# A change to a kernel

A Trainium2 kernel in raw Bass. Each change is traced through the code before it is run; then its result is given, and at the end why.

## The inputs

From the reference program:

~~~python
D_MODEL = 1024
BATCH = 1
SEQ = 256
DEPTH = 1
M_HEADS = 4
M_HEAD_DIM = 128
M_WIDTH = M_HEADS * M_HEAD_DIM
M_CONV = 4
M_CHUNK = 64
A_HEADS = 8
A_HEAD_DIM = 64
A_WIDTH = A_HEADS * A_HEAD_DIM
MOBA_BLOCK = 256
MOBA_TOPK = 3
Q_BLOCK = 64
ROPE_THETA = 10000.0
D_FF = ((8 * D_MODEL + 3 * 256 - 1) // (3 * 256)) * 256
N_MOD = 6
IN_SPLITS = (M_WIDTH, M_WIDTH, M_WIDTH, M_WIDTH, M_HEADS, M_HEADS, A_WIDTH, A_WIDTH, A_WIDTH, D_MODEL, D_MODEL)
D_IN = 4 * M_WIDTH + 2 * M_HEADS + 3 * A_WIDTH + 2 * D_MODEL
F_GATE_OFFSET = 4 * M_WIDTH + M_HEADS
RMS_EPS = 1e-6
DEPTH_2 = 2
N_MEM = 256
EPS = 1e-6
A_WIDTH_2 = 512
CONV_WIDTH = 3
POOL_WINDOWS = (2, 4, 8, 16)
POOL_GROUP = 128
B_WIDTH = 512
C_HEADS = 8
C_LATENT = 128
C_HEAD_DIM = 64
IDX_HEADS = 8
IDX_DIM = 64
DSA_TOPK_MAX = 256
Q_BLOCK_2 = 128
REL_BUCKETS = 32
REL_MAX_DIST = 128
D_HEADS = 4
D_KEY = 128
D_VAL = 128
CHUNK = 64
X_HEADS = 4
X_HEAD_DIM = 256
N_KEYS = 128
N_EXPERTS = 16384
PEER_HEADS = 8
PEER_TOPK = 16
def setup_inputs(seed=0):
    out = dict(first_inputs(seed))
    for name, value in second_inputs(seed + 1).items():
        if name != "x":
            out[name + "_2"] = value
    return out
def setup_inputs(seed=0):
    import zlib
    import numpy as np
    out = dict(_drawn_inputs(seed))
    spreads = {}
    factors = {'norm1_g': 7.333,
     'norm2_g': 4.44,
     'conv_b': 8.0,
     'm_norm_g': 7.896,
     'even_pool_scale_2': 3.864,
     'odd_kv_norm_2': 8.0,
     'odd_hg_norm_2': 8.0,
     'mem_norm_2': 8.0,
     'xattn_norm_2': 8.0,
     'peer_norm_2': 5.382,
     'final_norm_2': 2.826}
    for name, (base, spread) in spreads.items():
        noise = np.random.default_rng([zlib.crc32(name.encode()), seed]).standard_normal(out[name].shape)
        drawn = base * np.exp(spread * noise) if base else spread * noise
        out[name] = jnp.asarray(drawn.astype(out[name].dtype))
    for name, factor in factors.items():
        out[name] = (out[name] * factor).astype(out[name].dtype)
    return out
~~~

## The kernel

This version passes the check below. Parts that the changes do not touch are left out, as marked.

~~~python
from contextlib import ExitStack
import numpy as np
import concourse.bass as bass
from concourse import mybir
ALU = mybir.AluOpType
ACT = mybir.ActivationFunctionType
AXX = mybir.AxisListType.X
F32 = mybir.dt.float32
U32 = mybir.dt.uint32
I32 = mybir.dt.int32
F32R = mybir.dt.float32r
P = 128
S = 256
# ... lines 14 to 19 left out
REMOVED = -3e38
# ... lines 21 to 24 left out
CH, CR, CDH = 8, 128, 64
# ... lines 26 to 30 left out
PH, NK, PK = 8, 128, 16
SEL = PH * PK
# ... lines 33 to 38 left out
GROUPS = SEL // GROUP
DIAGS = 8
LEAD = 2
CHAINS = [(l, t) for l in range(2) for t in range(2)]
# ... lines 43 to 47 left out
for _n, _w in (("c", 8), ("mod1_b", 16), ("norm1", 8), ("b_qk", 8), ("conv_w", 32), ("conv_b", 8), ("even_conv", 12), ("pool_scale", 4)):
    COLS[_n] = (sum(w for _, w in COLS.values()), _w)
NCOL = sum(w for _, w in COLS.values())
CONST = {}
for _n, _w in (("ident", P), ("flip", P), ("ones", P), ("causal", 2 * S), ("tri", P), ("freq", 32), ("iota", 16)):
    CONST[_n] = (sum(w for _, w in CONST.values()), _w)
NCONST = sum(w for _, w in CONST.values())
SMALL = {}
for _n, _w in (("gates", KD * 8), ("pool_w", 4 * P), ("w_uv", CH * CDH)):
    SMALL[_n] = (sum(w for _, w in SMALL.values()), _w)
NSMALL = sum(w for _, w in SMALL.values())
ROWS = {}
for _n, _w in (("ada_b", 6 * D), ("gate_b", 8), ("b_n", 5 * BLK), ("b_g", 2 * D), ("m_norm", MW), ("gamma", 2 * 512),
               ("kv_norm", CR), ("hg_norm", 512), ("norm", 11 * D)):
    ROWS[_n] = (sum(w for _, w in ROWS.values()), _w)
NMASK = 2 + (len(LEVELS) - 1) * 2
class Plan:
    def __init__(self):
        self.first, self.fills, self.banks, self.former = {}, [], [], []
        self.marks, self.taken = 0, {"vector": 0, "scalar": 0}
        self.at, self.held, self.filled_last = 0, set(), {}
    def add(self, stage, n=1, taker="vector", marks=None, hold=False):
        self.first[stage] = len(self.fills), self.marks
# ... lines 71 to 83 left out
    def release(self, stage):
        first = self.first[stage][0]
        for n in (first, first + 1):
# ... lines 87 to 89 left out
    def mark(self, stage, i=0):
        return self.fills[self.first[stage][0] + i][0]
    def bank(self, stage, i=0):
        return self.banks[self.first[stage][0] + i]
    def before(self, stage, i=0):
        n = self.former[self.first[stage][0] + i]
        return None if n is None else self.fills[n][1:]
    def took(self, stage, i=0):
        return self.fills[self.first[stage][0] + i][1:]
def head_of(slot):
    return slot // 4 * 4 + slot % 2 * 2 + slot // 2 % 2
def place_of(slot, size):
    h = head_of(slot)
    return h // 2, slice(h % 2 * size, (h % 2 + 1) * size)
# ... lines 104 to 114 left out
def chain(p, c, t):
# ... lines 116 to 147 left out
    for n in range(PH // 2):
        p.add(f"p_q{n}.{c}", taker="scalar")
        p.add(f"p_s{n}.{c}", taker="scalar")
def joint(p):
# ... lines 152 to 163 left out
    for n in range(1, PH // 2):
# ... lines 165 to 173 left out
def make_plan():
# ... lines 175 to 213 left out
    for c in (2, 3):
        chain(p, c, CHAINS[c][1])
# ... lines 216 to 219 left out
def tiles_in_order():
# ... lines 221 to 230 left out
    for c in (2, 3):
# ... lines 232 to 234 left out
        t += [(f"p_q{n}.{c}", 0) for n in range(PH // 2)]
# ... lines 236 to 245 left out
def build(nc, io):
# ... lines 247 to 252 left out
    with ExitStack() as ctx:
        def sb(name, shape, dt=F32):
            return ctx.enter_context(nc.sbuf_tensor(name, shape, dt))
        def sem(name):
            return ctx.enter_context(nc.semaphore(name))
        X = sb("X", [P, NT, D])
# ... lines 259 to 273 left out
        arena = sb("arena", [P, 24576])
        banks = ctx.enter_context(nc.psum_tensor("banks", [P, 8, 512], F32))
        bias_scratch = nc.dram_tensor("bias_scratch", [8, 2 * S], F32).ap()
        def area(at, *shape):
            n = int(np.prod(shape))
            v = arena[:, at:at + n]
            if len(shape) == 1:
                return v
            names = "abc"[:len(shape)]
            return v.rearrange(f"p ({' '.join(names)}) -> p {' '.join(names)}", **dict(zip(names[1:], shape[1:])))
        def stat(at, *shape):
            n = int(np.prod(shape))
            v = st[:, at:at + n]
            if len(shape) == 1:
                return v
            names = "abc"[:len(shape)]
            return v.rearrange(f"p ({' '.join(names)}) -> p {' '.join(names)}", **dict(zip(names[1:], shape[1:])))
# ... lines 291 to 324 left out
        p_g = area(3072, NT, SEL)
        p_half, p_tanh, p_w = (area(3328 + SEL * i, SEL) for i in range(3))
# ... lines 327 to 331 left out
        p_act = area(24192, SEL)
        p_poly = area(24320, SEL)
        p_top = area(24448, PH, PK)
        p_eid = sb("p_eid", [P, NT, SEL], U32)
        p_idx = sb("p_idx", [P, 4, PK], U32)
        p_pos = sb("p_pos", [P, 2, PK], U32)
        p_bits = sb("p_bits", [P, 2, 2 * PK], U32)
        p_cand = sb("p_cand", [P, 2 * PK * PK])
        p_ab = sb("p_ab", [P, 2, 2 * PK])
        p_i12 = sb("p_i12", [P, 2, 2 * PK])
        lists = named_cols(small, SMALL, "pool_w").rearrange("p (a b k) -> p a b k", a=2, k=PK)
        p_v16, p_i16 = lists[:, 0], lists[:, 1]
        p_keys = [area(3712, 16, NK), area(7696, 16, NK)]
        p_work = [area(9856, 512), area(12816, 512)]
# ... lines 346 to 350 left out
        j_s = [[area(at, 4, NK) for at in (5760, 6272, 6784, 7296)], [area(at, 4, NK) for at in (10368, 10880, 13440, 13952)]]
        x_qT, x_PT, x_probs = area(9744, 8, P), area(10768, 4, NT, P), area(11792, 2, 512)
        p_qT, p_s = area(13840, 4, P), [area(at, 4, NK) for at in (9744, 10256, 10768, 16400)]
# ... lines 354 to 394 left out
        def S_(name):
            if name not in named:
                named[name] = sem(name)
            return named[name]
        class Steps:
# ... lines 400 to 406 left out
            def overlap(self, ins):
                n = self.count[id(self.own)] = self.count.get(id(self.own), 0) + 1
                ins.then_inc(self.own, 1)
                if n > 1:
                    self.eng.wait_ge(self.own, n - 1)
# ... lines 412 to 422 left out
        def after(eng, stage, i=0):
# ... lines 424 to 426 left out
        for n, (stage, i) in enumerate(tiles):
# ... lines 428 to 430 left out
            last = plan.first["down"][1] + i + 1 if stage == "down" else plan.mark(stage, i)
# ... lines 432 to 442 left out
            slot, turn = (PARTS * n + part) % RAW_RING, (PARTS * n + part) // RAW_RING
            eng.wait_ge(part_landed[slot], 16 * (turn + 1))
            return W[:, slot, :]
        def parts_before(n):
            return PARTS * split.index(n)
        def row_of(c, j):
            n = c * SEL + j
            return n, n % RING, n // RING
        def on_vector(n):
            return n % GROUP == 1 and n % SEL // GROUP in ADDED_IN[n // SEL]
        def added(n):
            return sum(on_vector(m) for m in range(n))
        gain_loads = [(7, 1), (8, 0), (9, 1), (7, 0), (8, 1), (9, 0), (10, 1)]
        gain_turn = {}
        for m, (_, slot) in enumerate(gain_loads):
# ... lines 458 to 463 stand in the diff
        @block.sync
        def _(sp):
            def row(dst, name, at=0, n=None):
                a, w = ROWS[name]
                n = n or w
                return sp.dma_start(dst, io["rows"][0:1, a + at:a + at + n].to_broadcast([P, n]))
            def next_gain(m, read):
                sp.wait_ge(S_("h_ready"), read)
                n, slot = gain_loads[m]
                row(gain[:, slot, :], "norm", n * D, D).then_inc(S_(f"late_gain_in{slot}"), 16)
            def load_keys(l):
                sp.dma_start(p_keys[l].rearrange("p a b -> p (a b)"), io["keys"][l]).then_inc(S_("keys_in"), 16)
            def load_masks(c):
                sp.wait_ge(pe_filled, plan.mark(f"p_s3.{c - 1}"))
                sp.wait_ge(S_("lists_ready"), PH)
                sp.dma_start(h_mask.rearrange("p a b -> p (a b)"), io["masks"]).then_inc(S_("masks_in"), 16)
            def tables(stage, i):
# ... lines 481 to 486 left out
                elif stage == "o_ik.2":
                    sp.wait_ge(S_("lists_ready"), PH)
# ... lines 489 to 497 left out
                elif i == 0 and stage in ("o_ql.2", "o_ql.3"):
# ... lines 499 to 501 left out
                    src = bass.AP(tensor=bias_scratch.tensor, offset=P * (1 - c % 2), ap=[[1, P], [2 * S, 8], [1, S]])
                    sp.dma_start(hankel.rearrange("p (h s) -> p h s", h=8), src).then_inc(S_("hankel_in"), 16)
# ... lines 504 to 533 left out
        def _(po):
            def row(dst, name, at=0, n=None):
                a, w = ROWS[name]
                n = n or w
                return po.dma_start(dst, io["rows"][0:1, a + at:a + at + n].to_broadcast([P, n]))
            po.dma_start(rel_sb[:], io["rel_bias"]).then_inc(S_("rel_in"), 16)
            po.dma_start(onehot, io["onehot"]).then_inc(S_("onehot_in"), 16)
            po.dma_start(pos_i[:], io["pos"]).then_inc(S_("pos_in"), 16)
            po.wait_ge(S_("h0T_split"), 2)
            po.dma_start(small[:], io["small"]).then_inc(S_("small_in"), 16)
            row(b_rows, "gate_b", 0, 8 + 5 * BLK).then_inc(S_("b_rows_in"), 16)
            after(po, "bias_rows")
            po.dma_start(bias_scratch, rb_sb).then_inc(S_("scratch_written"), 16)
# ... lines 547 to 550 left out
            def low(stage, i=None):
                first = tile_no[stage]
                count = sum(st == stage for st, _ in tiles) if i is None else 1
                for n in range(first + (i or 0), first + (i or 0) + count):
                    assert parts_before(n) == lows[0]
                    for part in range(PARTS):
                        slot = lows[0] % SPLIT_RING
                        lows[0] += 1
                        po.wait_ge(S_("hi_made"), lows[0])
                        po.tensor_tensor(W_lo[:, slot, :], W[:, (PARTS * n + part) % RAW_RING, :],
                                         W_hi[:, slot, :].bitcast(F32), ALU.subtract).then_inc(S_("lo_made"), 1)
            low("z_qk")
            low("z_n")
            po.wait_ge(S_("m_row_free"), 1)
            row(m_row, "m_norm").then_inc(S_("m_row_in"), 16)
            def load_gain(n):
                po.wait_ge(S_("h_ready"), NT * (n - 1))
                row(gain[:, n % 2, :], "norm", n * D, D).then_inc(S_(f"gain_in{n % 2}"), 16)
            po.wait_ge(pe_filled, plan.mark("ada11"))
# ... lines 570 to 573 left out
            po.wait_ge(pe_filled, plan.mark("merge", 15))
            po.dma_start(mem_in, io["mem"].rearrange("b (t p) d -> p (b t) d", p=P)).then_inc(S_("mem_in"), 16)
# ... lines 576 to 578 left out
            for i in range(1, NF // 2):
                low(f"ff_u{i}")
                if i == 5:
                    load_gain(4)
            low("down")
            po.wait_ge(pe_filled, plan.mark("down", 3))
            po.dma_start(e_mat.rearrange("p a b -> p (a b)"), io["pool_mat"]).then_inc(S_("mat_in"), 16)
            low("x_k0")
            low("x_v0")
            load_gain(5)
            low("e_pv")
            load_gain(6)
            low("e_u")
            low("e_c")
            low("e_b")
            low("x_q")
# ... lines 595 to 602 stand in the diff
                        po.wait_ge(rows_done, n - RING + 1 - added(n - RING + 1))
                    po.indirect_dma_start(rows[slot], None, io[f"uv{l}"],
                                          bass.IndirectOffsetOnAxis(ap=p_eid[:, t, j:j + 1], axis=0))\
                        .then_inc(row_landed[slot], 16)
        @block.tensor
        def _(pe):
            def claim(stage, i=0):
                b = plan.before(stage, i)
                if b:
                    pe.wait_ge(took[b[0]], b[1])
                return banks[:, plan.bank(stage, i), :]
            def busy(stage, n):
                bank = claim(stage)
                at, width = CONST["causal"]
                for _ in range(n):
                    pe.matmul(bank, ident, const[:, at:at + width], start=True, stop=True)
# ... lines 619 to 649 left out
            def cols_at(c, n):
                return slice(c, c + n)
# ... lines 652 to 664 left out
            def two_blocks(stage, i, c):
                return (stage, i, [(cols_at(b * S, S), cols_at(c + b * P, P), slice(0, S), True) for b in range(2)])
# ... lines 667 to 669 left out
            def natural(stage, n_tiles, act=None, first=None, at=0):
                first = tile_no[stage] if first is None else first
                for n in range(n_tiles):
                    product(first + n, [(stage, at + 2 * n + t, [(slice(0, BLK), slice(0, BLK), cols_at(t * P, P), False)])
# ... lines 674 to 699 left out
            def weighted(stage, i, t, heads, PT, values, width, n_keys, last, slot=lambda h: h):
                after(pe, last)
                bank = claim(stage, i)
                for j, h in enumerate(heads):
                    for s in range(n_keys(t)):
                        mm = pe.matmul(bank[:, j * width:(j + 1) * width], PT[:, slot(h), s, t * P:(t + 1) * P],
                                       values(h, s),
# ... lines 707 to 709 left out
            def weigh(g):
                c = at[0]
                for j in range(g * GROUP, (g + 1) * GROUP):
# ... lines 713 to 717 left out
                    for b in range(2):
                        mm = pe.matmul(banks[:, plan.bank(f"p_v{c}", b), :], diag[:, m % DIAGS, :],
                                       rows[slot][:, D + b * BLK:D + (b + 1) * BLK], start=j == 0, stop=j == SEL - 1)
# ... lines 721 to 751 left out
            wide = [(slice(0, BLK), slice(0, BLK), False)]
# ... lines 753 to 833 left out
            for p in range(2):
                bank = claim(f"m_g{p}")
                for h in range(2):
                    for t in range(NT):
                        g = gcol[:, t, 2 * p + h:2 * p + h + 1]
                        mm = pe.transpose(bank[:, h * S + t * P:h * S + (t + 1) * P], g.to_broadcast([P, P]), ident)
# ... lines 840 to 868 left out
            for c in range(2):
                n = tile_no["merge"] + 3 * c
                natural("merge", 2, first=n, at=8 * c)
# ... lines 872 to 941 left out
            for n in range(2):
                fills = [("e_out", 2 * n + t, [(slice(0, BLK), slice(0, BLK), cols_at(t * P, P), False)]) for t in range(NT)]
# ... lines 944 to 947 left out
            def odd(c, t):
                kt = t + 1
                turn_norm(c, 7, t)
                dense(f"o_ik.{c}", 0, [(slice(0, P + 8), slice(0, P + 8), False), (cols_at(S, P), cols_at(P + 8, P), True)])
# ... lines 952 to 988 left out
                for hd in range(HH):
                    d = slice(hd * P, (hd + 1) * P)
# ... lines 991 to 1229 left out
        def _(act):
# ... lines 1231 to 1249 left out
            def high_S(src, b):
                act.activation(HT_hi[:, b:b + src.shape[1], :], src, ACT.Copy).then_inc(S_("hT_hi"), 1)
# ... lines 1252 to 1270 left out
            def leave(name, u, p, t, PT, n_keys):
                bank = filled(act, f"{name}_t{u}")
                kt = n_keys(t)
                src = bank.rearrange("p (h s t) -> p h s t", h=2, s=NT)[:, :, 0:kt, :]
# ... lines 1275 to 1296 left out
            def top_exp(c, n):
                w = p_g[:, CHAINS[c][1], 2 * PK * n:2 * PK * (n + 1)]
                act.wait_ge(S_("top_ready"), (PH // 2) * c + n + 1)
# ... lines 1300 to 1311 left out
            def take(out, stage, i=0, cut=None, scale=None):
                bank = filled(act, stage, i)
                src = bank if cut is None else bank[:, cut]
                if len(out.shape) == 3:
                    src = src.rearrange("p (a b) -> p a b", a=out.shape[1])
# ... lines 1317 to 1397 left out
            for i in range(6):
                act.wait_ge(pe_filled, plan.mark(f"ff_u{NF // 2 - 1}") if i < 2 else plan.first["down"][1] + i - 1)
# ... lines 1400 to 1407 left out
            for b in range(2):
                act.wait_ge(pe_filled, plan.first["down"][1] + 5 + b)
# ... lines 1410 to 1432 left out
            def odd(c, t):
# ... lines 1434 to 1466 left out
                act.wait_ge(S_("lists_ready"), (PH // 2) * c - t)
# ... lines 1468 to 1478 left out
                for u in range(4):
# ... lines 1480 to 1482 left out
                    src = bank.rearrange("p (h s) -> p h s", h=2)[:, :, 0:kt * P]
# ... lines 1484 to 1499 left out
                for u in range(4):
                    bank = filled(act, f"o{c}_t{u}")
                    src = bank.rearrange("p (h s t) -> p h s t", h=2, s=NT)[:, :, 0:kt, :]
# ... lines 1503 to 1544 left out
            def cross_turned(c, p, out):
                bank = filled(act, f"x_t.{c}", p)
                src = bank.rearrange("p (h s t) -> p h s t", h=2, s=NT)
# ... lines 1548 to 1628 left out
        def _(v):
            step = Steps(v, "vector_step", "vector")
            def tt(out, a, b, op, signal=None):
                step(v.tensor_tensor(out, a, b, op), signal)
            def ts(out, a, s1, op0, s2=None, op1=None, signal=None):
                step(v.tensor_scalar(out, a, s1, s2, op0, op1) if op1 else v.tensor_scalar(out, a, s1, None, op0), signal)
            def stt(out, a, s, b, op0, op1, signal=None, accum=None):
                step(v.scalar_tensor_tensor(out=out, in0=a, scalar=s, in1=b, op0=op0, op1=op1, accum_out=accum), signal)
# ... lines 1637 to 1667 left out
            def split_T(stage):
                for i in range(4):
# ... lines 1670 to 1674 left out
                    step.free(v.tensor_tensor(HT_lo[p], bank, HT_hi[p].bitcast(F32), ALU.subtract), stage, i, wait=(i == 3))
# ... lines 1676 to 1680 left out
            def take_blocks(stage, n, dst, scale=None, first=0):
                for i in range(first, first + n):
# ... lines 1683 to 1685 left out
                    step.free(ins, stage, i, wait=(i == first + n - 1))
            def softmax_max(name, units, mask, scale, between={}):
                for u, (p, t) in enumerate(units):
# ... lines 1689 to 1694 left out
                    else:
                        ins = v.tensor_tensor(out, bank, mask(t).unsqueeze(1).to_broadcast([P, 2, S]), ALU.add)
# ... lines 1697 to 1750 left out
            tt(stat(448, 2 * KD), stat(448, 2 * KD), named_cols(cols, COLS, "mod1_b"), ALU.add)
            stt(scale, scale, 1.0, named_cols(cols, COLS, "norm1"), ALU.add, ALU.mult)
            def modulated(i):
                g, t = i // 2, i % 2
                bank = filled(v, "T0", i)
                for j in range(4):
# ... lines 1757 to 1759 left out
                    if j < 3:
                        step.overlap(ins)
                    else:
                        step.free(ins, "T0", i)
            def split_h0(i):
                g, t = i // 2, i % 2
                p = (slice(None), slice(4 * g, 4 * g + 4), slice(t * P, (t + 1) * P))
                splits[0] += 1
                v.wait_ge(S_("hT_hi"), splits[0])
                step(v.tensor_tensor(HT_lo[p], h0T[p], HT_hi[p].bitcast(F32), ALU.subtract), "h0T_split")
# ... lines 1770 to 1777 left out
            step(v.tensor_copy(c_rep, stat(620, 8).unsqueeze(2).to_broadcast([P, KD, P])), "c_ready")
# ... lines 1779 to 1793 left out
            step.free(v.tensor_tensor(gates, bank[:, 0:16].rearrange("p (t g) -> p t g", t=NT),
                                      b_rows[:, 0:8].unsqueeze(1).to_broadcast([P, NT, 8]), ALU.add), "z_gate")
            absf = stat(32, NT, 4)
            stt(absf, gates[:, :, 4:8], -1.0, gates[:, :, 4:8], ALU.mult, ALU.max, "absf_ready")
            cw, cb = named_cols(cols, COLS, "conv_w"), named_cols(cols, COLS, "conv_b")
            for b0 in range(0, 8, 2):
                for j in range(4):
                    for b in (b0, b0 + 1):
                        if j == 0:
                            step.overlap(v.tensor_scalar(qkT[:, b, :], qk_raw[:, b, 0:S], cw[:, b:b + 1], cb[:, b:b + 1],
                                                         ALU.mult, ALU.add))
                        else:
                            step.overlap(v.scalar_tensor_tensor(
# ... lines 1807 to 1818 left out
            ts(turns, turns, 12582912.0, ALU.subtract)
            for c in TWO_PI:
                stt(ang, turns, -c, ang, ALU.mult, ALU.add)
            ts(sc[:, 0, :, :], ang, 3.1415925, ALU.min, -3.1415925, ALU.max)
            stt(ang, ang, -1.0, ang, ALU.mult, ALU.max)
            ts(sc[:, 1, :, :], ang, -1.0, ALU.mult, float(np.float32(np.pi / 2)), ALU.add, signal="angle_ready")
            def rotate():
                v.wait_ge(S_("sincos_ready"), 1)
                for t in range(NT):
                    x = Z[:, t, AQ:AQ + 2 * AW].rearrange("p (h a d) -> p h a d", a=2, d=32)
                    tmp = [rope_t[:, j, :].rearrange("p (h d) -> p h d", d=32) for j in range(4)]
                    sin, cos = (sc[:, j, t, :].unsqueeze(1).to_broadcast([P, 16, 32]) for j in range(2))
                    x1, x2 = x[:, :, 0, :], x[:, :, 1, :]
                    for j, (a, b) in enumerate(((x1, cos), (x2, sin), (x2, cos), (x1, sin))):
                        tt(tmp[j], a, b, ALU.mult)
                    tt(x1, tmp[0], tmp[1], ALU.subtract)
                    tt(x2, tmp[2], tmp[3], ALU.add, "rope_done" if t else None)
# ... lines 1836 to 1845 left out
            stt(lf, gates[:, :, 4:8], 0.0, absf, ALU.min, ALU.subtract, "logf_ready")
            bank = filled(v, "m_cum")
            step.free(v.tensor_copy(cum, bank[:, 0:8].rearrange("p (t g) -> p t g", t=NT)), "m_cum")
            tt(gcol, gates[:, :, 0:4], cum, ALU.subtract, "g_ready")
# ... lines 1850 to 1856 left out
            def m_log(u):
                p, t = m_units[u]
                w = scrA[:, u % 2, :].rearrange("p (h s) -> p h s", h=2)
                tt(w, g_row[:, p, :].rearrange("p (h s) -> p h s", h=2),
                   causal[:, t, :].unsqueeze(1).to_broadcast([P, 2, S]), ALU.add)
                step(v.tensor_reduce(stat(616, 2), w, AXX, ALU.max))
# ... lines 1863 to 1865 left out
            for u, (p, t) in enumerate(m_units):
# ... lines 1867 to 1872 left out
                for h in range(2):
                    c = slice(h * S, (h + 1) * S)
                    ins = v.scalar_tensor_tensor(out=probs[:, u % 2, c], in0=bank[:, c], scalar=MDH ** -0.5,
# ... lines 1876 to 1890 left out
            tt(floor, cum, negM, ALU.subtract, "m_stab_ready")
            stt(den, den, -1.0, den, ALU.mult, ALU.max)
            v.wait_ge(S_("m_floor_ready"), 1)
            tt(den, den, floor, ALU.max)
# ... lines 1895 to 1897 left out
            for t in range(NT):
                bank = filled(v, "m_pv", t)
                step.free(v.tensor_tensor(hm[:, t, :].rearrange("p (h d) -> p h d", h=MH),
                                          bank.rearrange("p (h d) -> p h d", h=MH),
                                          den[:, t, :].unsqueeze(2).to_broadcast([P, MH, MDH]), ALU.mult), "m_pv", t)
# ... lines 1903 to 1906 left out
            for t in range(NT):
                x = hm[:, t, :]
                tt(x.rearrange("p (h d) -> p h d", h=MH), x.rearrange("p (h d) -> p h d", h=MH),
                   stat(104, NT, 4)[:, t, :].unsqueeze(2).to_broadcast([P, MH, MDH]), ALU.mult)
                tt(x, x, m_row, ALU.mult)
                tt(Z[:, t, MO:MO + MW], x, Z[:, t, MO:MO + MW], ALU.mult)
            a_units = [(p, t) for p in range(4) for t in range(NT)]
            softmax_max("a", a_units, lambda t: causal[:, t, :], ADH ** -0.5, ADA_IN_A)
            stt(mod[:, 4, :], mod[:, 4, :], 1.0, gain_of(1), ALU.add, ALU.mult)
# ... lines 1916 to 1922 left out
            for c in range(2):
# ... lines 1924 to 1928 left out
                for t in range(NT):
# ... lines 1930 to 1934 left out
                    tt(h, sg[:, t, :], sg[:, 2 + t, :], ALU.add, "merged_ready")
# ... lines 1936 to 1965 left out
            for i in range(2):
                b = slice(2 * i, 2 * i + 2)
                step.free(v.tensor_tensor(e_cu[:, b, 2:], filled(v, "e_c", i).rearrange("p (b t) -> p b t", b=2), e_u[:, b, :],
                                          ALU.mult), "e_c", i)
            for b in range(4):
                y = e_y[:, b, :]
                ts(y, e_cu[:, b, 0:S], ec[:, b:b + 1], ALU.mult)
                for j in (1, 2):
                    stt(y, e_cu[:, b, j:j + S], ec[:, 4 * j + b:4 * j + b + 1], y, ALU.mult, ALU.add)
# ... lines 1975 to 1984 left out
            for i in range(2):
                b = slice(2 * i, 2 * i + 2)
# ... lines 1987 to 1992 left out
            def dots(g):
                c = at[0]
                l, t = CHAINS[c]
# ... lines 1996 to 2002 left out
                e = slice(g * GROUP, (g + 1) * GROUP)
                a = p_act[:, e]
                step.overlap(v.scalar_tensor_tensor(out=p_half[:, e], in0=a, scalar=0.5, in1=p_g[:, t, e], op0=ALU.mult,
                                                    op1=ALU.mult))
                stt(p_poly[:, e], a, 0.044715, a, ALU.mult, ALU.mult)
                stt(p_poly[:, e], p_poly[:, e], 1.0, a, ALU.add, ALU.mult, "dots_ready")
                if g and on_vector(row_of(c, g * GROUP - 1)[0]):
# ... lines 2010 to 2012 left out
                    stt(X[:, t, :], rows[slot][:, D:2 * D], p_w[:, j:j + 1], X[:, t, :], ALU.mult, ALU.add, "row_added")
                work = p_work[CHAINS[min(c + 1, 3)][0]]
                if g - 3 in HEADS_AT[c]:
                    top_gates(*HEADS_AT[c][g - 3])
                if g - 1 in HEADS_AT[c]:
                    top_keys(*HEADS_AT[c][g - 1], work)
                if g in LISTS_AT[c]:
                    top_lists(*LISTS_AT[c][g])
                if g + 1 in HEADS_AT[c]:
                    top_heads(*HEADS_AT[c][g + 1], work)
# ... lines 2023 to 2033 left out
            def add_rows(c):
                t = CHAINS[c][1]
                v.wait_ge(rows_done, (c + 1) * SEL - added((c + 1) * SEL))
# ... lines 2037 to 2039 left out
            def norm1(c, n, t, signal="h_ready"):
# ... lines 2041 to 2048 left out
                stt(H[:, t, :], X[:, t, :], stat(608 + t, 1), g, ALU.mult, ALU.mult, signal)
# ... lines 2050 to 2052 left out
            def odd(c, t):
# ... lines 2054 to 2058 left out
                stt(h_tmp[:, 0, :], o_c[:, t, 0:P], 1.0, o_c[:, t, 0:P], ALU.mult, ALU.mult, accum=stat(288, 1))
                rstd(stat(288, 1), stat(290, 1), CR)
                v.wait_ge(S_("odd_in"), 48)
                stt(o_c[:, t, 0:P], o_c[:, t, 0:P], stat(290, 1), kv_row, ALU.mult, ALU.mult, "ckv_ready")
                top = h_x.rearrange("p a b -> p (a b)")
                if c == 2:
                    tt(top, lb_row[:, 0, :], lb_row[:, 1, :], ALU.max)
                    tt(lb_row[:, 0, :], lb_row[:, 0, :], top, ALU.subtract)
                    tt(lb_row[:, 1, :], lb_row[:, 1, :], top, ALU.subtract, "lb_diff")
                feed(2)
                if c == 2:
                    v.wait_ge(S_("lb_exp"), 1)
                    tt(top, lb_row[:, 0, :], lb_row[:, 1, :], ALU.add)
                    step(v.reciprocal(top, top))
                    tt(lb_row[:, 0, :], lb_row[:, 0, :], top, ALU.mult)
# ... lines 2074 to 2076 left out
                tt(h_f, h_f, lb_row[:, 1, :], ALU.mult)
                tt(h_f, h_f, lb_row[:, 0, :], ALU.add)
# ... lines 2079 to 2085 left out
                def scores(n):
                    bank = filled(v, f"h_s{n}.{c}").rearrange("p (h t) -> p h t", h=HH)
                    m = h_mask[:, 2 * n + 1, :].unsqueeze(1).to_broadcast([P, HH, P])
                    step.free(v.tensor_tensor(h_sc if n == 1 else h_tmp, bank, m, ALU.mult), f"h_s{n}.{c}")
                    if n > 1:
                        tt(h_sc, h_sc, h_tmp, ALU.add)
                for n in range(len(LEVELS)):
                    after(v, f"h_d{n}.{c}")
                    if n == 0 and t == 0:
                        tt(h_K0, h_kT, h_E[0], ALU.mult, "level_ready")
                    elif n == 0:
                        tt(h_E[0], h_qT, h_E[0], ALU.mult, "level_ready")
                    else:
                        tt(h_KE[n % 2], h_kT, h_E[n % 3], ALU.mult)
                        tt(h_E[n % 3], h_qT, h_E[n % 3], ALU.mult, "level_ready")
# ... lines 2101 to 2105 left out
                step.free(v.tensor_tensor(h_tmp, bank, ident.unsqueeze(1).to_broadcast([P, HH, P]), ALU.mult), f"h_diag.{c}")
                tt(h_sc, h_sc, h_tmp, ALU.add, "hscores_ready")
                feed(2)
                ts(o_iw, o_c[:, t, P:P + 8], IH ** -0.5, ALU.mult)
                score, work, mask = o_score[:, 0:n_keys], o_work[:, 0:n_keys], o_mask[:, 0:n_keys]
                for u in range(4):
                    after(v, f"idx.{c}", u)
                    for h in range(2):
# ... lines 2114 to 2117 left out
                        else:
                            stt(score, rel, o_iw[:, hd:hd + 1], score, ALU.mult, ALU.add, "rel_used" if h else None)
                tt(work, score, causal[:, t, 0:n_keys], ALU.add)
                feed()
                for r in range(TOPK // 8):
                    step(v.max(stat(464, 8), work))
                    step(v.match_replace(work, stat(464, 8), work, REMOVED))
                    if r == 3:
                        feed()
                ts(work, work, REMOVED / 2, ALU.is_gt, NEG, ALU.mult)
                tt(mask, work, causal[:, t, 0:n_keys], ALU.add)
# ... lines 2129 to 2131 left out
                tt(h_tmp.rearrange("p a b -> p (a b)"), h_o, h_o, ALU.mult)
                step(v.tensor_reduce(sq, h_tmp, AXX, ALU.add))
                rstd(sq, stat(304, 4), P)
                by_head = h_o.rearrange("p (h d) -> p h d", h=HH)
                tt(by_head, by_head, stat(304, 4).unsqueeze(2).to_broadcast([P, HH, P]), ALU.mult)
                tt(h_o, h_o, h_row, ALU.mult)
                tt(yd, h_o, h_g, ALU.mult, "yd_ready")
                feed()
                def largest(u):
# ... lines 2141 to 2144 left out
                    step.free(v.tensor_tensor(out, bank, mask.unsqueeze(1).to_broadcast([P, 2, n_keys]), ALU.add), f"o{c}_s{u}")
                    step(v.tensor_reduce(stat(616, 2), out, AXX, ALU.max))
# ... lines 2147 to 2172 left out
            def cross_max(c, p, bias):
                bank = filled(v, f"x_s.{c}", p).rearrange("p (h s) -> p h s", h=2)
                step(v.tensor_reduce(stat(616, 2), bank, AXX, ALU.max))
                ts(stat(bias + 2 * p, 2), stat(616, 2), -XDH ** -0.5, ALU.mult, signal="x_max_ready")
            def joint():
                for t in range(NT):
                    for p in range(2):
                        cross_max(t, p, (612, 320)[t])
                for t in range(NT):
                    for g in range(2):
                        take_weighted(f"x_pv.{t}", g, H[:, t, g * BLK:(g + 1) * BLK], stat((272, 328)[t] + 2 * g, 2), XDH)
                def add(i):
                    xs = X[:, i % 2, i // 2 * BLK:(i // 2 + 1) * BLK]
                    step.free(v.tensor_tensor(xs, filled(v, "x_o", i), xs, ALU.add), "x_o", i)
                for i in range(3):
                    add(i)
# ... lines 2189 to 2197 stand in the diff
            o_iw = stat(312, 8)
            def top16(jobs):
                for values, index, src, work in jobs:
                    step.overlap(v.max(values[:, 0:8], src))
                for values, index, src, work in jobs:
                    step.overlap(v.max_index(index[:, 0:8], values[:, 0:8], src))
                for values, index, src, work in jobs:
                    step.overlap(v.match_replace(work, values[:, 0:8], src, REMOVED))
                for values, index, src, work in jobs:
                    step.overlap(v.max(values[:, 8:16], work))
# ... lines 2208 to 2250 stand in the diff
                step(v.tensor_reduce(stat(616, 2), g, AXX, ALU.add))
                step(v.reciprocal(stat(616, 2), stat(616, 2)))
                tt(g, g, stat(616, 2).unsqueeze(2).to_broadcast([P, 2, PK]), ALU.mult)
# ... lines 2254 to 2262 stand in the diff
            joint()
            drain()
            lead(1)
            add_rows(0)
            feed()
            for c in (2, 3):
                t = CHAINS[c][1]
                odd(c, t)
                cross(c, t)
                queries(c, t)
                drain()
                lead(c)
                add_rows(c - 1)
                feed()
            feed(2)
# ... lines 2278 to 2285 left out
        at, n = CONST[name]
# ... lines 2287 to 2319 left out
def lay_out(a):
    def std(w):
        k = w.shape[0] // P
        return w.reshape(k, P, w.shape[1]).transpose(1, 0, 2).reshape(P, -1)
    def cut(w):
        return [std(w[:, c:c + BLK]) for c in range(0, w.shape[1], BLK)]
    w_in = a["w_in"][0]
    o = MW * 4 + 2 * MH
    ada = cut(a["ada_w"][0])
    kv = [cut(w) for w in a["xattn_wkv_2"]]
    t = ada[:4] + cut(w_in[:, 0:2 * MW]) + cut(w_in[:, 2 * MW:4 * MW]) + cut(w_in[:, o:o + 3 * AW]) + ada[4:]
# ... lines 2331 to 2336 left out
    t += cut(a["w_out"][0])
    for i in range(NF // 2):
        c = slice(2 * P * i, 2 * P * (i + 1))
# ... lines 2340 to 2342 left out
    e = cut(a["even_w_in_2"][0])
    t += kv[0] + [e[3], e[0], e[1], e[2]] + cut(np.roll(a["even_w_out_2"][0], -512, 0))
    wi = a["odd_w_in_2"][0]
    for l in range(2):
        if l:
            c0 = 1024
            iq0, ik0, iw0, h0 = c0 + CR, c0 + CR + 512, c0 + CR + 576, c0 + CR + 584
# ... lines 2350 to 2352 left out
            hq, hf, hi, hg = cut(wi[:, h0:h0 + 2048])
            t += [hf, hi, hg, hq] + cut(wi[:, iq0:iq0 + 512]) + cut(wi[:, 0:1024])
            t += cut(a["odd_w_out_2"][0])
        t += cut(a["xattn_wq_2"][l]) + cut(a["xattn_wo_2"][l]) + cut(a["peer_wq_2"][l])
# ... lines 2357 to 2372 left out
    pos = a["positions"].reshape(NT, P).T
    keys = a["peer_keys_2"].transpose(0, 4, 1, 2, 3).reshape(2, P, 16 * NK)
    return {"weights": weights, "cols": cols, "small": small, "rows": rows, "pos": pos, "rel_bias": a["rel_bias_2"],
# ... lines 2376 to 2378 left out
def kernel(**inputs):
# ... lines 2380 to 2383 left out
    io = {n[3:]: nc.dram_tensor(n, x.shape, mybir.dt.from_np(x.dtype), kind="ExternalInput").ap() for n, x in arrays.items()}
# ... lines 2385 to 2387 left out
~~~

## The check

Each version is built for the chip and then run in the instruction-level simulator with its race detector on. The run must end, and the outputs must be finite and agree with the reference within bounds. A version can fail by a data race, a semaphore race, a deadlock, NaN or inf, wrong values, a read of memory that it has not written, or a refusal by the build. The simulator fills memory that was never written with NaN and refuses most reads of bytes that still belong to an earlier tile. The race detector takes semaphore waits and drains, with what follows from them, as order. Queue order serves between TensorE's matmuls and transposes, except in the row-tile case below; on another engine it does not order a compute instruction's write after an earlier compute instruction's read, whatever the distance. It also counts as data races, when nothing orders them, two engines on one PSUM bank and 32-partition quadrant, reads included; two matmuls from different row tiles of one tiling mode into one bank and quadrant; and two Pool instructions in which different Q7 cores both read or both write the same 16 partitions, the cores being counted from each operand's start partition. A wait on an engine's compute instruction covers its earlier compute instructions. Most reads of SBUF or PSUM bytes last written under another tensor's name are refused, padding included.

## Change 1, to the kernel above

~~~diff
--- before.py
+++ after.py
@@ -458,6 +458,9 @@
             gain_turn[m] = slot, 16 * sum(s == slot for _, s in gain_loads[:m + 1])
         norm_gain = {(2, 7): 0, (2, 8): 1, (2, 9): 2, (3, 7): 3, (3, 8): 4, (3, 9): 5}
         norms_by_chain = [(t, n) for n in (5, 6) for t in range(NT)] + [(c, n) for c in (2, 3) for n in (7, 8, 9)]
+        def keys_at(c):
+            whole = list(range(0, SEL, 2 * PK))
+            return whole if c == 1 else [0, PK] + whole[1:]
         def norms_at(c, n):
             return NT * 5 + norms_by_chain.index((c, n)) + 1
         block = ctx.enter_context(nc.Block())
@@ -595,8 +598,8 @@
             for c, (l, t) in enumerate(CHAINS):
                 for j in range(SEL):
                     n, slot, turn = row_of(c, j)
-                    if j % (2 * PK) == 0:
-                        po.wait_ge(S_("eid_ready"), c * (PH // 2) + j // (2 * PK) + 1)
+                    if j in keys_at(c):
+                        po.wait_ge(S_("eid_ready"), sum(len(keys_at(b)) for b in range(c)) + keys_at(c).index(j) + 1)
                     if n >= RING and on_vector(n - RING):
                         po.wait_ge(S_("row_added"), added(n - RING + 1))
                     elif n >= RING:
@@ -2189,9 +2192,7 @@
                 norm1(0, 6, 0)
                 add(3)
                 norm1(1, 6, 1)
-                top_lists(0, 0)
-                top_heads(0, 0, p_work[0])
-                top_keys(0, 0, p_work[0])
+                first_heads(0, p_work[0])
                 top_gates(0, 0)
                 lead(0)
                 feed()
@@ -2208,43 +2209,52 @@
                 for values, index, src, work in jobs:
                     step.overlap(v.max_index(index[:, 8:16], values[:, 8:16], work))
                 step.all()
-            def top_lists(c, n):
+            def top_lists(c, n, first=0, end=2):
                 after(v, f"p_s{n}.{c}")
                 b0, src, work = 4 * n, j_s[c][n] if c < 2 else p_s[n], p_work[c // 2]
-                top16([(p_v16[:, b0 + j, :], p_idx[:, j, :], src[:, j, :], work[:, j * NK:(j + 1) * NK]) for j in range(4)])
-                step(v.tensor_copy(p_i16[:, b0:b0 + 4, :], p_idx[:]), "lists_ready")
-            def top_heads(c, n, work):
-                h0 = 2 * n
-                v16 = p_v16.rearrange("p (h a) k -> p h a k", a=2)[:, h0:h0 + 2]
-                shape = [P, 2, PK, PK]
-                tt(p_cand[:].rearrange("p (h a b) -> p h a b", a=PK, b=PK), v16[:, :, 0, :].unsqueeze(3).to_broadcast(shape),
+                lists = range(2 * first, 2 * end)
+                top16([(p_v16[:, b0 + j, :], p_idx[:, j, :], src[:, j, :], work[:, j * NK:(j + 1) * NK]) for j in lists])
+                step(v.tensor_copy(p_i16[:, b0 + 2 * first:b0 + 2 * end, :], p_idx[:, 2 * first:2 * end, :]),
+                     "lists_ready" if end == 2 else None)
+            def top_heads(c, n, work, first=0, end=2):
+                h0, size = 2 * n + first, end - first
+                v16 = p_v16.rearrange("p (h a) k -> p h a k", a=2)[:, h0:h0 + size]
+                shape = [P, size, PK, PK]
+                tt(p_cand[:, 0:size * S].rearrange("p (h a b) -> p h a b", a=PK, b=PK), v16[:, :, 0, :].unsqueeze(3).to_broadcast(shape),
                    v16[:, :, 1, :].unsqueeze(2).to_broadcast(shape), ALU.add)
-                cut = [slice(h * S, (h + 1) * S) for h in range(2)]
-                top16([(p_top[:, h0 + h, :], p_pos[:, h, :], p_cand[:, cut[h]], work[:, cut[h]]) for h in range(2)])
-                top = p_top[:, h0:h0 + 2, :]
-                tt(gates_of(c, n), top, top[:, :, 0:1].to_broadcast([P, 2, PK]), ALU.subtract, "top_ready")
+                cut = [slice(h * S, (h + 1) * S) for h in range(size)]
+                top16([(p_top[:, h0 + h, :], p_pos[:, h, :], p_cand[:, cut[h]], work[:, cut[h]]) for h in range(size)])
+                top = p_top[:, h0:h0 + size, :]
+                tt(gates_of(c, n)[:, first:end, :], top, top[:, :, 0:1].to_broadcast([P, size, PK]), ALU.subtract,
+                   "top_ready" if end == 2 else None)
             def gates_of(c, n):
                 return p_g[:, CHAINS[c][1], 2 * PK * n:2 * PK * (n + 1)].rearrange("p (h k) -> p h k", h=2)
-            def top_keys(c, n, work):
-                t, n_top = CHAINS[c][1], 2 * PK
-                pos = p_pos[:].rearrange("p h k -> p (h k)")
-                step.overlap(v.tensor_scalar(p_bits[:, 0, :], pos, 4, None, ALU.logical_shift_right))
-                step(v.tensor_scalar(p_bits[:, 1, :], pos, 15, None, ALU.bitwise_and))
-                step(v.tensor_copy(p_ab[:], p_bits[:]))
-                i16 = p_i16.rearrange("p (h a) k -> p h a k", a=2)[:, 2 * n:2 * n + 2]
-                eq = [p_cand[:], work]
+            def top_keys(c, n, work, first=0, end=2):
+                t, n_top, size = CHAINS[c][1], (end - first) * PK, end - first
+                pos = p_pos[:, 0:size, :].rearrange("p h k -> p (h k)")
+                step.overlap(v.tensor_scalar(p_bits[:, 0, 0:n_top], pos, 4, None, ALU.logical_shift_right))
+                step(v.tensor_scalar(p_bits[:, 1, 0:n_top], pos, 15, None, ALU.bitwise_and))
+                step(v.tensor_copy(p_ab[:, :, 0:n_top], p_bits[:, :, 0:n_top]))
+                i16 = p_i16.rearrange("p (h a) k -> p h a k", a=2)[:, 2 * n + first:2 * n + end]
+                eq = [p_cand[:, 0:size * S], work[:, 0:size * S]]
                 for a in range(2):
                     step.overlap(v.tensor_tensor(eq[a].rearrange("p (n m) -> p n m", m=PK),
-                                                 p_ab[:, a, :].unsqueeze(2).to_broadcast([P, n_top, PK]),
+                                                 p_ab[:, a, 0:n_top].unsqueeze(2).to_broadcast([P, n_top, PK]),
                                                  iota.unsqueeze(1).to_broadcast([P, n_top, PK]), ALU.is_equal))
                 for a in range(2):
                     eq4 = eq[a].rearrange("p (h k m) -> p h k m", k=PK, m=PK)
-                    step.overlap(v.tensor_tensor(eq4, eq4, i16[:, :, a, :].unsqueeze(2).to_broadcast([P, 2, PK, PK]), ALU.mult))
+                    step.overlap(v.tensor_tensor(eq4, eq4, i16[:, :, a, :].unsqueeze(2).to_broadcast([P, size, PK, PK]), ALU.mult))
                 for a in range(2):
-                    step.overlap(v.tensor_reduce(p_i12[:, a, :], eq[a].rearrange("p (n m) -> p n m", m=PK), AXX, ALU.add))
+                    step.overlap(v.tensor_reduce(p_i12[:, a, 0:n_top], eq[a].rearrange("p (n m) -> p n m", m=PK), AXX, ALU.add))
                 step.all()
-                stt(p_eid[:, t, n_top * n:n_top * (n + 1)], p_i12[:, 0, :], float(NK), p_i12[:, 1, :], ALU.mult, ALU.add,
+                at = 2 * PK * n + first * PK
+                stt(p_eid[:, t, at:at + n_top], p_i12[:, 0, 0:n_top], float(NK), p_i12[:, 1, 0:n_top], ALU.mult, ALU.add,
                     "eid_ready")
+            def first_heads(c, work):
+                for h in range(2):
+                    top_lists(c, 0, h, h + 1)
+                    top_heads(c, 0, work, h, h + 1)
+                    top_keys(c, 0, work, h, h + 1)
             def top_gates(c, n):
                 g = gates_of(c, n)
                 v.wait_ge(S_("top_exp"), (PH // 2) * c + n + 1)
@@ -2254,9 +2264,7 @@
             def queries(c, t):
                 norm1(c, 9, t)
                 feed(4)
-                top_lists(c, 0)
-                top_heads(c, 0, p_work[1])
-                top_keys(c, 0, p_work[1])
+                first_heads(c, p_work[1])
                 feed()
                 top_gates(c, 0)
                 feed()
~~~

### Trace

1. The hunks in order.
- `keys_at(c)`: trip indices at which the gather queue waits, `[0,32,64,96]` for c = 1, `[0,16,32,64,96]` otherwise.
- The Pool gather loop: the threshold on `eid_ready`.
- `joint`: three calls become `first_heads(0, p_work[0])`.
- `top_lists`, `top_heads`, `top_keys`: new `first`, `end`, cutting `p_v16`, `p_idx`, `p_i16`, `p_cand`, `p_top`, `p_pos`, `p_g`, `p_bits`, `p_ab`, `p_i12`, `p_eid`; `lists_ready` and `top_ready` are raised only if `end == 2`.
- `first_heads`: one pass per head (h = 0, then 1).
- `queries`: three calls become `first_heads(c, p_work[1])`.

2. `eid_ready` counts. `first_heads` runs `top_keys` twice, each ending in `"eid_ready"`. It is called in `joint` for chain 0 and in `queries` for chains 2 and 3. Chain 1's heads must come from `top_keys(*HEADS_AT[c][g - 1], work)`; the `HEADS_AT` table is left out. With three further whole pairs in chains 0, 2 and 3, and four in chain 1, the increments are 5, 4, 5, 5. Thresholds: c = 0, j = 0 → 1, j = 16 → 2, j = 32 → 3, j = 96 → 5; c = 1, j = 0 → 6, j = 96 → 9; c = 2, j = 0 → 10, j = 16 → 11; c = 3, j = 96 → 19. They agree with 5+4+5+5 = 19, and each increment comes from the one Vector stream.

3. `p_eid` columns. `at = 2 * PK * n + first * PK`: h = 0 writes 0:16, h = 1 writes 16:32, and a whole pair with n = 3 writes 96:128. The gather of j = 0..15 reads columns 0..15 after threshold 1 while Vector writes 16..31. Those bytes are disjoint, and j = 16 waits for 2.

4. Does the late `lists_ready` upset its waiters? `"lists_ready" if end == 2 else None` keeps one increment per n: 4 per chain, 8 after chains 0 and 1, matching `sp.wait_ge(S_("lists_ready"), PH)` and `(PH // 2) * c - t`. It fires on the second half, after both halves of the score bank copy have been read. The counts hold.

5. Does `top_exp` see both heads' gates? It reads `2 * PK * n:2 * PK * (n + 1)` after `top_ready` reaches 4c+n+1. The h = 0 write to `gates_of(c, n)[:, 0:1, :]` is an earlier Vector instruction, and `"top_ready"` rides on the h = 1 write. A wait on a compute instruction covers that engine's earlier compute instructions, so both halves are ordered.

6. Shapes and slices. For h = 1, n = 0 in `top_lists`: `lists` = 2, 3; `src[:, 2:4]`; `work` columns 256:512; `p_idx[:, 2:4]` copied to `p_i16[:, 2:4]`. In `top_heads`: h0 = 1, size = 1, `p_cand[:, 0:256]`, `p_pos[:, 0]`, `p_top[:, 1]`, shape [P, 1, 16, 16]. In `top_keys`: n_top = 16, `p_bits[:, :, 0:16]`, `eq` of 256 columns, `i16` head 1. Every slice but `src[:, 2:4]` has its writer in the same pass. `p_pos[:, 0, :]` is written by this pass's `top16` before `top_keys` reads it.

7. Instruction spacing inside `top16`. `overlap` reads:
`n = self.count[...] + 1; ins.then_inc(self.own, 1); if n > 1: self.eng.wait_ge(self.own, n - 1)`.
After the n-th instruction it waits for n-1 completions. The following instruction can therefore start with the n-th still in flight: order is guaranteed only at distance two or more. How do the job counts fare?

8. `top_lists` now has two jobs instead of four. Numbering from k: `max` job 0 = k, `max` job 1 = k+1, `max_index` job 0 = k+2. After k+1 the wait is for k, so k+2 sees its `values[:, 0:8]`. `match_replace` job 0 = k+4 and the second `max` job 0 = k+6, which reads `work` written by k+4; the wait after k+5 covers it. The second `max_index` at k+8 follows k+6 likewise. Two jobs are just enough.

9. `top_heads` with size = 1 builds `for h in range(size)`: one job. The stream becomes
- k: `v.max(values[:, 0:8], src)` writes `p_top[:, h0, 0:8]`, then waits for k-1;
- k+1: `v.max_index(index[:, 0:8], values[:, 0:8], src)` reads that same `p_top[:, h0, 0:8]`, with no wait on k;
- k+2: `v.match_replace(work, ...)` writes `work[:, 0:256]`, after a wait for k;
- k+3: `v.max(values[:, 8:16], work)` reads `work[:, 0:256]`, with k+2 not waited for;
- k+4: `max_index` of 8:16 reads what k+3 has just written.
Three read-after-write pairs stand at distance one. `step.all()` comes only after the last of them. The old pair call had two jobs and kept distance two.

10. Could Vector's queue order close step 9? The Trainium skill's VectorE page says the pipeline drain does not make a same-engine read-after-write safe and reports stale reads between two consecutive Vector instructions with no semaphore. Between compute instructions of one engine the detector accepts waits and drains as order, and queue order only on TensorE. The body of `overlap` fills lines 407 to 411, all printed; its wait is for n-1. Nothing printed separates k from k+1.

11. `top_keys` with one head. `overlap` on bits row 0 then `step` on row 1: disjoint rows, and the later `step` form orders what follows (its body is left out, but `tt` chains throughout rely on it). The three `for a in range(2)` loops still hold two instructions each: `is_equal` a=0, a=1, then `mult` a=0 at distance two, then the reduction at distance two, then `step.all()`. The loop count did not shrink with size, so these pairs are ordered.

12. Operands and space: no new buffer, no Pool or PSUM operand is introduced, and `max` still runs over 256 or 128 columns. No circular wait appears, since `eid_ready` is raised before the work that depends on the gathers.

13. Weighing. Counts, columns and shapes agree. The single-job `top16` leaves `max` → `max_index`, and `match_replace` → `max`, unordered on Vector. It happens on every schedule, at the first `first_heads(0, p_work[0])` in `joint`, before any gather. The forecast is that the race detector stops there on `p_top` with a data race; wrong values would be a lesser alternative.

Verdict before the run: it fails with a data race (chance of passing: 4 in 100).

### Result

The version failed with a data race.

~~~text
RaceCondition: Single-core race (core 0)
READ(arena) without proper synchronization with prior op WRITE(arena) which is DVE instruction #471, but this READ is only synchronized with DVE instructions through #470.
Prior Instruction I-15926 : DVE Max wait:S[vector_step]>=269 out=[dt.float32@arena_set+24448:[[24576, 128], [1, 8]]] in=[dt.float32@p_cand_set:[[512, 128], [1, 256]]]  update:S[vector_step]++1
Current Instruction I-15928 : DVE MaxIndex wait:S[vector_step]>=269 out=[dt.uint32@p_pos_set:[[32, 128], [1, 8]]] in=[dt.float32@arena_set+24448:[[24576, 128], [1, 8]], dt.float32@p_cand_set:[[512, 128], [1, 256]]]  update:S[vector_step]++1
~~~

## Trying a fix

Step 9 found this. The message's I-15926 is its instruction k, the `Max` that is DVE #471 and writes arena+24448, which is `p_top`. I-15928 is k+1, the `MaxIndex`, ordered only through #470. Both carry the wait for 269.

~~~diff
--- before.py
+++ after.py
@@ -2199,14 +2199,15 @@
             o_iw = stat(312, 8)
             def top16(jobs):
+                issue = step.overlap if len(jobs) > 1 else step
                 for values, index, src, work in jobs:
-                    step.overlap(v.max(values[:, 0:8], src))
+                    issue(v.max(values[:, 0:8], src))
                 for values, index, src, work in jobs:
-                    step.overlap(v.max_index(index[:, 0:8], values[:, 0:8], src))
+                    issue(v.max_index(index[:, 0:8], values[:, 0:8], src))
                 for values, index, src, work in jobs:
-                    step.overlap(v.match_replace(work, values[:, 0:8], src, REMOVED))
+                    issue(v.match_replace(work, values[:, 0:8], src, REMOVED))
                 for values, index, src, work in jobs:
-                    step.overlap(v.max(values[:, 8:16], work))
+                    issue(v.max(values[:, 8:16], work))
                 for values, index, src, work in jobs:
-                    step.overlap(v.max_index(index[:, 8:16], values[:, 8:16], work))
+                    issue(v.max_index(index[:, 8:16], values[:, 8:16], work))
                 step.all()
             def top_lists(c, n, first=0, end=2):
~~~

With one job each instruction goes through `step`, which likely waits for its own completion, as the `v.max` and `v.match_replace` chain in `odd` relies on. All three distance-one pairs are then closed, and calls with two or four jobs keep their spacing. No buffer or named signal count changes. The remaining risk is a second fault in the per-head order of chains 0, 2 and 3, or in the left-out body of `Steps`; both look small. Chance of passing: 88 in 100.

The patched version passed the check.

The run confirms that going through `step` orders the one-job pairs; the patched version was not run on a chip. The patch cures the fault and keeps the change. It gives up one overlap: `match_replace` now likely also waits for the first `max_index`, whose result it does not read. The forecast's reading of `step` rested on its left-out body. The code shows no other one-job call to mend.

## Why change 1 failed

What decides the case is the rule in the Trainium skill's VectorE page: the engine's drain does not make a same-engine read-after-write safe, and stale reads were measured between consecutive Vector instructions with no semaphore.

Before the change `range(2)` put the other head's instruction between each write and its reader, so the n-1 wait covered the writer.

On a chip. The failing version could therefore use stale top values (not run).

The trace in hindsight. The forecast was right. Step 9 decided it, and step 10 confirmed that nothing printed closes the gap. Step 13 placed the fault correctly, at the first `first_heads(0, p_work[0])` and on `p_top`.

Step 2 rested on the left-out `HEADS_AT`, and step 11 on the left-out body of `step`. The patched version passed with the code of both unchanged, which bears out the trigger counts, column slices and two-instruction loops as far as the check goes. The two further pairs of step 9 were not named by the message; the patched version has neither gap, since `issue` covers all five calls.

To carry over. When a change cuts the number of interleaved jobs in a Vector sequence whose wait trails by one instruction, recount the distance between each write and its reader at the smallest job count. With one job it drops to one, which that wait does not cover.
